# A change to a kernel

A Trainium2 kernel in raw Bass. Each change is traced through the code before it is run; then its result is given, and at the end why.

## The inputs

From the reference program:

~~~python
D_MODEL = 1024
BATCH = 1
SEQ = 512
DEPTH = 2
DEC_BATCH = 8
DEC_SEQ = 8
PAST_LEN = 256
PAGE_SIZE = 128
HEAD_DIM = 64
CONV_K = 4
RMS_EPS = 1e-6
MLP_HIDDEN = 4 * D_MODEL
QUERY_BLOCK = 128
N_AB = (DEPTH + 1) // 2
N_CD = DEPTH // 2
SSM_HEADS = D_MODEL // 64
SSM_HEAD_DIM = 64
SSM_INNER = SSM_HEADS * SSM_HEAD_DIM
SSM_GROUPS = 2
SSM_STATE = 128
SSM_CONV_DIM = SSM_INNER + 2 * SSM_GROUPS * SSM_STATE
SSM_CHUNK = 128
NSA_HEADS = D_MODEL // 64
NSA_KV_HEADS = 2
NSA_REP = NSA_HEADS // NSA_KV_HEADS
NSA_BLOCK = 64
NSA_TOPK = 16
NSA_WINDOW = 512
NSA_CMP_HIDDEN = 256
GDN_HEADS = D_MODEL // 128
GDN_HEAD_DIM = 128
GDN_WIDTH = GDN_HEADS * GDN_HEAD_DIM
GDN_CHUNK = 64
DIL_PATTERNS = ((128, 1), (512, 4), (2048, 16))
DIL_GROUPS = len(DIL_PATTERNS)
DIL_HEADS_PER_GROUP = 8
AB_IN = SSM_INNER + SSM_CONV_DIM + SSM_HEADS + NSA_HEADS * HEAD_DIM + 6 * NSA_KV_HEADS * HEAD_DIM + 3 * NSA_HEADS
AB_MIX = SSM_INNER + NSA_HEADS * HEAD_DIM
NEG = -1e30
~~~

The reference program's inputs, by name, type and shape:

~~~text
x_prompt: float32 [1, 512, 1024]
x_sample: float32 [8, 8, 1024]
cache_ssm_conv: float32 [1, 8, 3, 1536]
state_ssm: float32 [1, 8, 16, 64, 128]
cache_nsa_kv: float32 [1, 20, 128, 4, 2, 64]
cache_nsa_win_kv: float32 [1, 8, 256, 2, 2, 64]
cache_gdn_conv: float32 [1, 8, 3, 3072]
state_gdn: float32 [1, 8, 8, 128, 128]
cache_dil0_kv: float32 [1, 8, 128, 2, 8, 64]
cache_dil1_kv: float32 [1, 8, 256, 2, 8, 64]
cache_dil2_kv: float32 [1, 8, 256, 2, 8, 64]
page_table: int32 [8, 2]
norm_mix_pre: float32 [2, 1024]
norm_mix_post: float32 [2, 1024]
norm_mlp_pre: float32 [2, 1024]
norm_mlp_post: float32 [2, 1024]
mlp_w1: float32 [2, 1024, 4096]
mlp_w2: float32 [2, 4096, 1024]
ab_w_in: float32 [1, 1024, 4416]
ab_w_out: float32 [1, 2048, 1024]
ssm_conv_w: float32 [1, 4, 1536]
ssm_conv_b: float32 [1, 1536]
ssm_dt_bias: float32 [1, 16]
ssm_a_log: float32 [1, 16]
ssm_d: float32 [1, 16]
ssm_norm_w: float32 [1, 1024]
nsa_pe_k: float32 [1, 64, 64]
nsa_pe_v: float32 [1, 64, 64]
nsa_ck_w1: float32 [1, 4096, 256]
nsa_ck_w2: float32 [1, 256, 64]
nsa_cv_w1: float32 [1, 4096, 256]
nsa_cv_w2: float32 [1, 256, 64]
cd_w_in: float32 [1, 1024, 8720]
cd_w_out: float32 [1, 1536, 1024]
gdn_conv_w: float32 [1, 4, 3072]
gdn_dt_bias: float32 [1, 8]
gdn_a_log: float32 [1, 8]
gdn_norm_w: float32 [1, 128]
~~~

## The kernel

This version passes the check below. Parts that the changes do not touch are left out, as marked.

~~~python
from contextlib import ExitStack, contextmanager
import numpy as np
import concourse.bass as bass
from concourse import mybir
F32 = mybir.dt.float32
F32R = mybir.dt.float32r
I32 = mybir.dt.int32
ALU = mybir.AluOpType
ACT = mybir.ActivationFunctionType
AX = mybir.AxisListType
P = 128
D = 1024
# ... lines 13 to 18 left out
TOK = SEQ + TS
# ... lines 20 to 90 left out
    K.at = {}
# ... lines 92 to 157 left out
    K.chunks = plan
    K.end, K.split_at, K.split_chunks = [], [], []
# ... lines 160 to 166 left out
    K.hi_sent = K.lo_sent = 0
# ... lines 168 to 171 left out
    K.high_slot, K.high_free, held = [], [], {}
# ... lines 173 to 222 left out
def inv_rms(act, K, ss, n, summed, count, link):
    act.wait_ge(summed, count)
    act.activation(ss, ss, ACT.Ln, scale=1.0 / n, bias=K.eps[0:ss.shape[0], :]).then_inc(link, 1)
    act.wait_ge(link, 1)
    return act.activation(ss, ss, ACT.Exp, scale=-0.5)
def half_of(b):
    return slice(b * HALF, (b + 1) * HALF)
def first_norm(nc, K, HW):
    XS = K.YT[:, 0:KT, :].rearrange("p k n -> p (k n)").rearrange("p (t d) -> p t d", t=TT)
    table = K.table
    with ExitStack() as ctx:
        SQ = ctx.enter_context(nc.sbuf_tensor("fn_sq", [P, 2, TOK], F32))
        SS = ctx.enter_context(nc.sbuf_tensor("fn_ss", [P, TOK], F32))
        RS = ctx.enter_context(nc.sbuf_tensor("fn_rs", [P, TOK], F32))
        with stage(nc, "small_turned", "small_out", "turned", "x_dve", "x_act", "sq_done", "added", "summed", "rs_link", "rs_done",
# ... lines 238 to 271 left out
            def _(act):
# ... lines 273 to 282 left out
                act.activation(in_halves(RS[:]), K.PS[:, 6:8, 0:HALF], ACT.Ln, scale=1.0 / D, bias=K.eps[:]).then_inc(rs_link, 1)
                act.wait_ge(rs_link, 1)
                act.activation(RS[:], RS[:], ACT.Exp, scale=-0.5).then_inc(rs_done, 1)
# ... lines 286 to 290 left out
            def _(dve):
# ... lines 292 to 310 left out
                for k in range(KT + 1):
                    if k < KT:
                        dve.scalar_tensor_tensor(K.HT[:, k, 0:TOK], K.XT[:, k, 0:TOK], K.normT[:, 0, k:k + 1], RS[:],
# ... lines 314 to 352 left out
def project(nc, K, name, units, masks=None, sync=None):
# ... lines 354 to 417 left out
def initialise(nc, K):
    with ExitStack() as ctx:
        def tmp(name, shape, dt=I32):
            return ctx.enter_context(nc.sbuf_tensor(name, shape, dt))
# ... lines 422 to 430 left out
        with stage(nc, "iota_done", "dve_link", "x_zero") as (block, iota_done, dve_link, x_zero):
# ... lines 432 to 445 left out
            def _(pool):
                pool.memset(K.eps[:], EPS).then_inc(x_zero, 1)
# ... lines 448 to 522 left out
class LevelMasks:
    def __init__(self, nc, ctx):
        self.diff, self.xr, self.fi, self.pi, self.t1, self.t2, self.lo = (
            ctx.enter_context(nc.sbuf_tensor(f"l_{n}", [P, P], I32)) for n in ("diff", "xr", "fi", "pi", "t1", "t2", "lo"))
# ... lines 527 to 541 left out
class DilatedMasks:
    def __init__(self, nc, ctx):
        def tmp(name, shape):
            return ctx.enter_context(nc.sbuf_tensor(f"j_{name}", shape, I32))
# ... lines 546 to 608 left out
def project_conv(nc, K, name, first, n_ch, HW, bias, SX, keep, work, RS=None):
# ... lines 610 to 615 left out
    before = K.end[first - 1] if first else 0
    last_chunk = first + n_ch // 2 - 1
    n_sums, pairs = (0, 4) if RS is None else (RS.shape[1], 3)
    with stage(nc, f"{name}_raw", f"{name}_kept", f"{name}_tap", f"{name}_conv",
# ... lines 620 to 631 left out
        def _(pe):
            for u in range(n_ch):
# ... lines 634 to 638 left out
                if 0 <= u - 4 < n_sums:
# ... lines 640 to 643 left out
                    pe.matmul(K.PS[:, 6, :], K.ones[:], RS[:, i, 0:SEQ], start=True, stop=True)
                    pe.matmul(K.PS[:, 7, 0:TS], K.ones[:], RS[:, i, SEQ:TOK], start=True, stop=True).then_inc(summed, 1)
# ... lines 646 to 650 left out
        def _(act):
            for u in range(n_ch):
# ... lines 653 to 664 left out
                if 0 <= u - 4 < n_sums:
                    act.wait_ge(summed, u - 3)
                    act.copy(RS[:, u - 4, 0:SEQ], K.PS[:, 6, :])
                    act.copy(RS[:, u - 4, SEQ:TOK], K.PS[:, 7, 0:TS]).then_inc(sum_kept, 1)
                if u >= 1:
                    silu(act, u - 1)
                if 0 <= u - 1 < n_sums:
                    act.wait_ge(silu_done, u)
                    act.activation(RS[:, u - 1, :], SX[:, u - 1, 0:TOK], ACT.Square).then_inc(squared, 1)
            silu(act, n_ch - 1)
        @block.vector
        def _(dve):
            dve.wait_ge(zeroed, 3)
            n = 0
            for u in range(n_ch):
# ... lines 680 to 687 left out
                for i in range(CONVK):
                    w = wT[:, u, i:i + 1]
                    xp, xs = XC[:, u % 2, i:i + SEQ], s[:, :, i:i + NS]
                    if i == 0:
                        if bias:
# ... lines 693 to 732 left out
def ssm(nc, K, HW):
    NCH = SCONV // P
    with ExitStack() as ctx:
        def sb(name, shape):
            return ctx.enter_context(nc.sbuf_tensor(name, shape, F32))
# ... lines 738 to 747 left out
        with ExitStack() as c2:
# ... lines 749 to 753 left out
            with stage(nc, "rows_in", "kept_turned", "kept_out", "padded", "dt_out", "dt_mm", "dve_link", "exp_in", "exp_out",
# ... lines 755 to 769 left out
                def _(act):
# ... lines 771 to 776 left out
                    act.activation(rowp[:, 0, :], rowp[:, 0, :], ACT.Exp).then_inc(exp_out, 1)
                    act.wait_ge(exp_in, 1)
                    act.activation(sm[0][:], sm[0][:], ACT.Exp, scale=-1.0).then_inc(exp_out, 1)
                    split_high(K, act, K.at["dt"] + 1)
                    act.wait_ge(cum_out, 1)
                    act.activation(lf, lf, ACT.Exp).then_inc(exp_out, 1)
                    act.activation(ef, af, ACT.Exp).then_inc(exp_out, 1)
# ... lines 784 to 821 left out
def ssd_tiles(nc, K, SX, Y, dt, la, dlast, acs, eacs, rowp, h0a):
    with ExitStack() as ctx:
        def sb(name, shape):
            return ctx.enter_context(nc.sbuf_tensor(name, shape, F32))
# ... lines 826 to 839 left out
        with ExitStack() as c2:
# ... lines 841 to 844 left out
            with stage(nc, "tr_done", "x_copied", "ul_ready", "yd_ready", "tok_ready", "cb_done", "cb_masked", "r_done", "r_read",
# ... lines 846 to 955 left out
                def _(act):
# ... lines 957 to 962 left out
                    def exps(t, hq):
# ... lines 964 to 966 left out
                        act.activation(m, m, ACT.Exp, scale=-1.0).then_inc(m_exp, 1)
                    def decay_masks(t):
                        for hq in range(4):
# ... lines 970 to 974 left out
                            for e in range(4):
                                h = 4 * hq + e
                                act.activation(M[:, t % 2, h, :], R[:, e, :], ACT.Relu, scale=-1.0, bias=acs[:, t, h:h + 1])
                            act.activation(ehl[:, t % 2, 4 * hq:4 * hq + 4], R[:, :, P - 1], ACT.Exp).then_inc(r_read, 1)
# ... lines 979 to 1040 left out
def ssd_sample(nc, K, Y, la, eacs, xdw, Btok, H, tmp, h0T, CTm, low, h0, request_state):
    HP = SH // 2
    GROUPS = 4
    with ExitStack() as ctx:
# ... lines 1045 to 1049 left out
        with stage(nc, "lax_ready", "bm_ready", "turned", "t_copied", "yoff_done", "cd_mm", "cd_ready", "s_mm", "s_read",
# ... lines 1051 to 1056 left out
            def _(act):
                for b in range(NB):
# ... lines 1059 to 1062 left out
                    if b == 0:
                        act.wait_ge(cd_mm, 1)
                        act.activation(cdv[:].rearrange("p q b -> p (q b)"), K.PS[:, 6, 0:HP * NB],
                                       ACT.Exp).then_inc(cd_ready, 1)
# ... lines 1067 to 1242 left out
def nsa(nc, K):
    with ExitStack() as ctx:
        def sb(name, shape):
            return ctx.enter_context(nc.sbuf_tensor(name, shape, F32))
# ... lines 1247 to 1313 left out
def nsa_compress(nc, K, chunk, rows, pe_rows, w2, QT, KV, KTT, KCT, VC, VCZ, PCT, GT):
# ... lines 1315 to 1328 left out
    with stage(nc, "pe_turned", "k_turned", "k_copied", "turned", "t_copied", "hid_silu", "hid_turned", "hid_copied", "out_mm",
# ... lines 1330 to 1336 left out
        def _(act):
# ... lines 1338 to 1342 left out
            act.activation(flat, flat, ACT.Exp, scale=SCALE).then_inc(exp_done, 1)
# ... lines 1344 to 1471 left out
def nsa_prompt(nc, K, QT, KV, KTT, VCZ, PCT, GT, VC, GS):
    units = [(m, i, j) for m in range(REP) for i in range(NT) for j in range(2)]
    N = len(units)
    with ExitStack() as ctx:
        def sb(name, shape):
            return ctx.enter_context(nc.sbuf_tensor(name, shape, F32))
# ... lines 1478 to 1482 left out
        with stage(nc, "s_mm", "nm_ready", "exp_done", "r_ready", "p_even", "p_odd", "turned", "t_act", "t_dve", "pv_done",
# ... lines 1484 to 1519 left out
            def _(pe):
# ... lines 1521 to 1557 left out
                for s in range(N + 3):
                    if s < N:
                        scores(s)
                    if 2 <= s < N + 2:
# ... lines 1562 to 1565 left out
            def _(act):
# ... lines 1567 to 1572 left out
                for u in range(N):
# ... lines 1574 to 1579 left out
                    for g in range(2):
                        act.wait_ge(nm_ready, 2 * u + g + 1)
                        act.activation(E[:, u % 3, g, 0:L], E[:, u % 3, g, 0:L], ACT.Exp, scale=-1.0,
                                       bias=mx[:, u % 3, g:g + 1], accum_out=sm[:, u % 3, g:g + 1]).then_inc(exp_done, 1)
                for u in range(N - 3, N):
                    evacuate(u)
            @block.gpsimd
            def _(pool):
                for u in range(N):
# ... lines 1589 to 1601 left out
            def _(dve):
# ... lines 1603 to 1630 left out
                for s in range(N + 3):
                    if s >= 3:
                        evacuate(s - 3)
                    if s < N:
                        front(s)
                    if 1 <= s <= N:
# ... lines 1637 to 1640 left out
def nsa_sample(nc, K, KV, KTT, KCT, GS):
# ... lines 1642 to 1645 left out
    with ExitStack() as ctx:
        def sb(name, shape):
            return ctx.enter_context(nc.sbuf_tensor(name, shape, F32))
# ... lines 1649 to 1658 left out
        with stage(nc, "k_turned", "k_copied", "c_mm", "c_ready", "c_exp", "s_mm", "nm_ready", "exp_done", "p_ready",
# ... lines 1660 to 1724 left out
            def _(act):
# ... lines 1726 to 1731 left out
                for b in range(NB):
# ... lines 1733 to 1736 left out
                    for j in range(2):
                        act.wait_ge(nm_ready, 2 * b + j + 1)
                        act.activation(E[:, b % 4, cols[j]], E[:, b % 4, cols[j]], ACT.Exp, scale=-1.0, bias=mx[:, b, j:j + 1],
                                       accum_out=sm[:, b, j:j + 1]).then_inc(exp_done, 1)
                    if b == 0:
                        act.wait_ge(c_ready, 1)
                        act.activation(Pc[:], Pc[:], ACT.Exp, scale=SCALE).then_inc(c_exp, 1)
# ... lines 1744 to 1812 left out
def chain_rms(K, act, C, b, n):
    rs = K.PS[:, C.bank + b, 0:HALF]
    act.wait_ge(C.ones, n)
    act.activation(rs, rs, ACT.Ln, scale=1.0 / D, bias=K.eps[:]).then_inc(C.link, 1)
    act.wait_ge(C.link, n)
    act.activation(rs, rs, ACT.Exp, scale=-0.5).then_inc(C.rs, 1)
def chain_rms_both(K, act, C):
    rs = [K.PS[:, C.bank + b, 0:HALF] for b in range(2)]
    for b in range(2):
        act.wait_ge(C.ones, 2 + b)
        act.activation(rs[b], rs[b], ACT.Ln, scale=1.0 / D, bias=K.eps[:]).then_inc(C.link, 1)
    act.wait_ge(C.link, 3)
    for b in range(2):
        act.activation(rs[b], rs[b], ACT.Exp, scale=-0.5).then_inc(C.rs, 1)
def chain_x(K, dve, C, b, ks, n=None):
# ... lines 1828 to 1870 left out
def half_product(K, pe, out, wh, wl, c, b, C=None):
# ... lines 1872 to 1894 left out
def layer_tail(nc, K, layer, parts):
# ... lines 1896 to 1899 left out
    before = K.end[mix - 1]
# ... lines 1901 to 1909 left out
    with ExitStack() as ctx:
        def sb(name, shape, dt=F32):
            return ctx.enter_context(nc.sbuf_tensor(f"lt{layer}_{name}", shape, dt))
# ... lines 1913 to 1915 left out
        K.WX = sb("WX", [P, 2, KT * CW], F32R)
        AH, ACC = high_low("AH", [P, NA, TOK])
        SQ1 = sb("SQ1", [P, 2, 2, HALF])
        K.SS1, K.SS2 = sb("SS1", [P, 2, HALF]), sb("SS2", [P, 2, HALF])
        K.SQ2 = sb("SQ2", [P, 4, HALF])
# ... lines 1921 to 2298 left out
def gdn(nc, K):
    with ExitStack() as ctx:
        def sb(name, shape):
            return ctx.enter_context(nc.sbuf_tensor(name, shape, F32))
# ... lines 2303 to 2309 left out
        HH = GH // 2
        for p in range(2):
            with ExitStack() as c2:
                SX = c2.enter_context(nc.sbuf_tensor(f"g_SX{p}", [P, 3 * HH, TP], F32))
                cols = gdn_cols(p)
                with ExitStack() as c3:
                    keep = c3.enter_context(nc.sbuf_tensor(f"g_keep{p}", [P, 12, 27], F32))
                    RS = c3.enter_context(nc.sbuf_tensor(f"g_RS{p}", [P, 2 * HH, TOK], F32))
                    project_conv(nc, K, f"gconv{p}", K.at["gconv"] + 6 * p, 12, HW[:, p], False, SX, keep, high, RS)
                    gdn_l2norm(nc, K, SX, RS, HH, keep, rows, cols, C, gates_and_betas(high), HH * p)
# ... lines 2320 to 2325 left out
def gdn_scalars(nc, K, chunk, C, HW):
    U = TT * GH
    with ExitStack() as ctx:
        def sb(name, shape):
            return ctx.enter_context(nc.sbuf_tensor(name, shape, F32))
# ... lines 2331 to 2338 left out
        with stage(nc, "rows_in", "conv_in", "conv_turned", "padded", "ba_out", "ba_turned", "exp_in", "exp_out", "g_ready", "cum_mm",
# ... lines 2340 to 2349 left out
                pool.memset(BAT[:, TOK:TP], 0.0).then_inc(padded, 1)
                masks.draw(pool)
                split_low(K, pool, chunk + 1)
            @block.scalar
            def _(act):
                split_high(K, act, chunk)
                act.dma_start(rowp[:, 0, :], K.gdn_a_log[0].partition_broadcast(P)).then_inc(rows_in, 16)
                act.dma_start(rowp[:, 1, :], K.gdn_dt_bias[0].partition_broadcast(P)).then_inc(rows_in, 16)
                act.dma_start(C.nw[:], K.gdn_norm_w[0].unsqueeze(1), allow_slow_non_contiguous=True).then_inc(rows_in, 16)
                act.wait_ge(K.mm, K.end[chunk])
                act.copy(in_halves(BAT[:, 0:TOK]), K.PS[0:2 * GH, 0:2, 0:HALF]).then_inc(ba_out, 1)
                act.wait_ge(ba_turned, 1)
                act.activation(C.beta[:], K.PS[:, 2, 0:2 * U].rearrange("p (t c) -> p t c", t=TT)[:, :, 0:GH],
                               ACT.Sigmoid).then_inc(exp_out, 1)
                act.wait_ge(rows_in, 48)
                act.activation(rowp[:, 0, :], rowp[:, 0, :], ACT.Exp).then_inc(exp_out, 1)
                act.wait_ge(exp_in, 1)
                act.activation(sm[0][:], sm[0][:], ACT.Exp, scale=-1.0).then_inc(exp_out, 1)
                split_high(K, act, chunk + 1)
                act.wait_ge(cum_out, 1)
                act.activation(dlf, dlf, ACT.Exp).then_inc(exp_out, 1)
                act.activation(eg[:], gcf, ACT.Exp).then_inc(exp_out, 1)
            @block.tensor
            def _(pe):
                half_width_products(K, pe, split_wait(K, pe, chunk), 2 * GH, 0).then_inc(K.mm, 1)
                pe.wait_ge(ba_out, 1)
                pe.wait_ge(padded, 1)
                for t in range(TT):
                    last = pe.transpose(K.PS[:, 2, t * 16:(t + 1) * 16], BAT[:, t * P:(t + 1) * P], K.ident[0:16, 0:16])
                last.then_inc(ba_turned, 1)
                pe.wait_ge(conv_in, 16 * 12)
                for p in range(2):
                    last = turn_conv_rows(K, pe, rows[p], 5 + p, 12, n_rows)
                last.then_inc(conv_turned, 1)
                pe.wait_ge(g_ready, 1)
                for t in range(TT):
                    pe.matmul(K.PS[:, 3, t * GH:(t + 1) * GH], K.U5[:, t, :], C.g[:, t, :], start=True, stop=True)
                    last = pe.matmul(K.PS[:, 4, t * GH:(t + 1) * GH], K.ones[:] if t < NT else K.B8[:], C.g[:, t, :],
                                     start=True, stop=True)
                last.then_inc(cum_mm, 1)
            @block.vector
            def _(dve):
                masks.build(K, dve)
                do = Chain(dve, dve_link)
                dve.wait_ge(exp_out, 2)
                dve.wait_ge(ba_turned, 1)
                do(dve.tensor_tensor(C.g[:], K.PS[:, 2, 0:2 * U].rearrange("p (t c) -> p t c", t=TT)[:, :, GH:],
                                     bc(rowp[:, 1, :], 1, TT), ALU.add))
                dve.scalar_tensor_tensor(sm[0][:], gf, -1.0, gf, ALU.mult, ALU.max).then_inc(exp_in, 1)
                dve.wait_ge(exp_out, 3)
                log1p_series(do, dve, gf, sm[0][:], sm[1][:], sm[2][:])
                do(dve.tensor_tensor(C.g[:], C.g[:], bc(rowp[:, 0, :], 1, TT), ALU.mult))
                dve.tensor_scalar(gf, gf, -1.0, None, ALU.mult).then_inc(g_ready, 1)
                dve.wait_ge(conv_turned, 1)
                for p in range(2):
                    dve.tensor_copy(HW[:, p].rearrange("p c n -> p (c n)"), K.PS[:, 5 + p, 0:12 * n_rows])
                dve.wait_ge(cum_mm, 1)
                do(dve.tensor_copy(gcf, K.PS[:, 3, 0:U]))
                dve.tensor_tensor(dlf, K.PS[:, 4, 0:U], gcf, ALU.subtract).then_inc(cum_out, 1)
                dve.wait_ge(exp_out, 5)
                dve.tensor_tensor(bef, betaf, eg[:], ALU.mult)
def gates_and_betas(high):
    return [(high[:, (7 - 7 * a) * TP:(8 - 7 * a) * TP], high[:, (5 - 4 * a) * TP:(6 - 4 * a) * TP]) for a in range(2)]
def gdn_l2norm(nc, K, SX, RS, n_q, keep, rows, cols, C, first, h0):
    N = RS.shape[1]
    with stage(nc, "logged", "rs_ready", "used", "kept_turned", "kept_out") as (
            block, logged, rs_ready, used, kept_turned, kept_out):
        @block.sync
        def _(sp):
            sp.wait_ge(kept_out, 3)
            store_conv_state(K, sp, rows, K.o_gdn_conv_p[0], K.o_gdn_conv_s[0], cols)
        @block.tensor
        def _(pe):
            turn_kept(K, pe, keep, 12).then_inc(kept_turned, 1)
        @block.gpsimd
        def _(pool):
            for a, (gates, betas) in enumerate(first):
                g, b = (ap.rearrange("p (t n) -> p t n", n=P) for ap in (gates, betas))
                pool.tensor_tensor(g, K.U5, bc(C.g[:, :, h0 + a], 2, P), ALU.mult)
                pool.tensor_tensor(b, bc(K.ident[:], 1, TT), bc(C.beta[:, :, h0 + a], 2, P), ALU.mult)
# ... lines 2430 to 2436 stand in the diff
            for i in range(3):
                dve.tensor_copy(rows[0:27, 512 * i:512 * (i + 1)], K.PS[0:27, 5 + i, :]).then_inc(kept_out, 1)
            for i in range(N):
                x = SX[:, i, 0:TOK]
                dve.wait_ge(rs_ready, i // 2 + 1)
                dve.scalar_tensor_tensor(x, x, P ** -0.5 if i < n_q else 1.0, RS[:, i, :], ALU.mult, ALU.mult).then_inc(used, 1)
def gdn_norm(nc, K, C, SX, high, N, h0):
    tiles = [SX[:, i, 0:TOK] for i in range(N)]
    ys = [K.YT[:, h0 + i, 0:TOK] for i in range(N)]
    RS = high[:, 0:N * TOK].rearrange("p (s n) -> p s n", s=N)
    with stage(nc, "squared", "summed", "logged", "rs_ready", "gated", "used") as (
            block, squared, summed, logged, rs_ready, gated, used):
        @block.sync
        def _(sp):
            sp.wait_ge(K.state_out, 16 * K.n_state_out)
        @block.tensor
        def _(pe):
            for i in range(N):
                pe.wait_ge(squared, i + 1)
                pe.matmul(K.PS[:, i, :], K.ones[:], RS[:, i, 0:SEQ], start=True, stop=True)
                pe.matmul(K.PS[:, 4, i * TS:(i + 1) * TS], K.ones[:], RS[:, i, SEQ:TOK], start=True, stop=True).then_inc(summed, 1)
        @block.scalar
        def _(act):
            for i in range(N):
                act.activation(RS[:, i, :], tiles[i], ACT.Square).then_inc(squared, 1)
            act.wait_ge(summed, N)
            act.activation(RS[:, :, 0:SEQ], K.PS[:, 0:N, :], ACT.Ln, scale=1.0 / P, bias=K.eps[:])
            act.activation(RS[:, :, SEQ:TOK], K.PS[:, 4, 0:N * TS].rearrange("p (s n) -> p s n", s=N), ACT.Ln,
                           scale=1.0 / P, bias=K.eps[:]).then_inc(logged, 1)
            act.wait_ge(logged, 1)
            for i in range(N):
                act.activation(RS[:, i, :], RS[:, i, :], ACT.Exp, scale=-0.5).then_inc(rs_ready, 1)
        @block.vector
        def _(dve):
            for i in range(N):
                dve.scalar_tensor_tensor(ys[i], tiles[i], C.nw[:, 0:1], ys[i], ALU.mult, ALU.mult).then_inc(gated, 1)
            for i in range(N):
                dve.wait_ge(gated, i + 1)
                dve.wait_ge(rs_ready, i + 1)
                dve.tensor_tensor(ys[i], ys[i], RS[:, i, :], ALU.mult).then_inc(used, 1)
LEVELS = 7
def gdn_pair(nc, K, C, SX, bigs, S, pair, h_base):
    heads = (2 * pair, 2 * pair + 1)
    last_pair = 2 * pair + 2 == GH // 2
    B = []
    for a in range(2):
        b = Ctx()
        b.big = big = bigs[a]
        tiles = [big[:, i, :] for i in range(8)]
        b.XS, b.AL, b.TM, b.E, b.DT, b.LT, b.QKD, b.TT = tiles
        b.UG, b.IB = (b.TT, b.LT) if pair else gates_and_betas(bigs[0].rearrange("p s n -> p (s n)"))[a]
        b.VNm = big[0:TS, 0:2, :].rearrange("p s n -> p (s n)")[:, 0:NB * P].rearrange("p (b n) -> p b n", b=NB)
        b.VN4 = big[0:TS, 0:2, :].rearrange("p s n -> p (s n)")[:, NB * P:(NB + 1) * P]
        b.kbg = K.X[:, 3584 + TP * a:3584 + TP * (a + 1)]
        b.S = S[:, heads[a], :]
        b.S0 = K.X[:, 1536 + D * a:1536 + D * (a + 1)].rearrange("p (b n) -> p b n", b=NB)
        h = heads[a]
        b.q, b.k, b.v = SX[:, h, :], SX[:, 4 + h, :], SX[:, 8 + h, :]
        b.kdec, b.vb, b.w, b.qg, b.O = b.k, b.v, b.LT, b.DT, b.q
        b.h = h_base + h
        b.bank = 4 * a
        b.A = K.PSF[:, 2048 * a:2048 * a + TP]
        b.Bp = K.PSF[:, 2048 * a + 1024:2048 * a + 1024 + TP]
        B.append(b)
    def t5(ap):
        return ap.rearrange("p (t n) -> p t n", n=P)
    def tile_(ap, t):
        return ap[:, t * P:(t + 1) * P]
    KS = range(1, LEVELS)
    pe_steps = (["R", "BR", "kk", "qk", "ktok", "vtok", "turnT"]
                + [x for k in KS for x in [("X", k)] + ([("T", k - 1)] if k > 1 else []) + [("TX" if k < LEVELS - 1 else "TXT", k)]]
                + ["w"] + [x for t in range(NT) for x in (("vn", t), ("s", t))] + ["svn", "svt", "so", "ss"])
    act_steps = (["E", "DT", "vb", "TM"] + [("XS", k) for k in KS] + ["w"] + [("VN", t) for t in range(NT)]
                 + ["VT", "VN4", "O"])
    dve_steps = (["DT", "LT1", "LT", "QKD", "TT0", "tok"]
                 + [x for k in KS for x in ([("TM", k), ("TT", k)] if k < LEVELS - 1 else [("TT", k)])]
                 + [("S", t) for t in range(NT)] + ["VNm", "S0"])
    pool_steps = ["L0"] + [("AL", k) for k in KS] + ["qg"]
    at = [{s: i + 1 for i, s in enumerate(steps)} for steps in (pe_steps, act_steps, dve_steps, pool_steps)]
    PE, AC, DV, PO = at
    with stage(nc, "pe_0", "pe_1", "act_0", "act_1", "dve_0", "dve_1", "pool_0", "pool_1", "s0_in", "dve_link") as (
# ... lines 2518 to 2553 left out
        def _(act):
            for a, b in enumerate(B):
                act.wait_ge(dves[a], DV["DT"])
                act.activation(b.E, b.A, ACT.Exp).then_inc(acts[a], 1)
                act.activation(b.DT, b.DT, ACT.Exp).then_inc(acts[a], 1)
# ... lines 2559 to 2747 left out
def dilated(nc, K):
    HP = DH // 2
    with ExitStack() as ctx:
        def sb(name, shape):
            return ctx.enter_context(nc.sbuf_tensor(name, shape, F32))
        K.MS = sb("MS", [P, OLD])
        K.HM = sb("HM", [P, 2])
# ... lines 2755 to 2855 left out
def dilated_prompt_heads(nc, K, q_tiles, KD, V, spare):
    HP = DH // 2
    units = [(hp, i) for hp in range(HP) for i in range(NT)]
    N = len(units)
# ... lines 2860 to 2864 left out
    with ExitStack() as ctx:
        nm = ctx.enter_context(nc.sbuf_tensor("f_nm", [P, 3, 2], F32))
        sm = ctx.enter_context(nc.sbuf_tensor("f_sm", [P, 3, 2], F32))
# ... lines 2868 to 2870 left out
        first_turn = [next(t for t, (v, _, _) in enumerate(turns) if v == u) for u in range(N)] + [len(turns)]
        with stage(nc, "s_near", "s_mm", "nm_ready", "exp_done", "p_ready", "turned", "t_out", "pv_done", "y_out",
# ... lines 2873 to 2888 left out
            def _(pe):
# ... lines 2890 to 2927 left out
                for s in range(N + 2):
                    if s < N:
# ... lines 2930 to 2937 left out
            def _(act):
                def exponential(u, e):
                    n = len(keys(units[u][1])) * P
                    act.wait_ge(nm_ready, 2 * u + e + 1)
                    act.activation(SE[u % 3][:, e, 0:n], SE[u % 3][:, e, 0:n], ACT.Exp, scale=-1.0, bias=nm[:, u % 3, e:e + 1],
# ... lines 2943 to 2950 left out
                for s in range(N + 2):
# ... lines 2952 to 2955 left out
                    if s < N:
# ... lines 2957 to 2959 left out
                    if s < N:
                        exponential(s, 1)
            @block.vector
            def _(dve):
# ... lines 2964 to 2985 left out
                for s in range(N + 2):
                    if 1 <= s <= N:
                        back(s - 1, 0)
                        back(s - 1, 1)
                    if s < N:
# ... lines 2991 to 3006 left out
def dilated_sample(nc, K, q_tiles, KD, V, spare):
# ... lines 3008 to 3016 left out
    with ExitStack() as ctx:
        mx = ctx.enter_context(nc.sbuf_tensor("v_mx", [P, 2], F32))
        sm = ctx.enter_context(nc.sbuf_tensor("v_sm", [P, 2], F32))
        with stage(nc, "k_turned", "k_copied", "q_ready", "s_mm", "nm_ready", "exp_done", "p_ready", "turned", "t_copied", "tn_copied",
# ... lines 3021 to 3107 left out
            def _(act):
                for s in range(NB + 1):
# ... lines 3110 to 3122 left out
                    if s < NB:
                        act.wait_ge(nm_ready, s + 1)
                        act.activation(E[:, s % 2, :], E[:, s % 2, :], ACT.Exp, scale=SCALE, bias=mx[:, s % 2:s % 2 + 1],
# ... lines 3126 to 3184 left out
def build(nc, K, upto=99):
    SPENT.clear()
    with ExitStack() as ctx:
        def sb(name, shape, dt=F32):
            return ctx.enter_context(nc.sbuf_tensor(name, shape, dt))
        def sem(name):
            return ctx.enter_context(nc.semaphore(name))
        K.n_phys = K.nsa_kv.shape[1]
        K.PS = ctx.enter_context(nc.psum_tensor("PS", [P, 8, 512], F32))
        K.PSF = K.PS[:].rearrange("p b n -> p (b n)")
# ... lines 3195 to 3197 left out
        K.X = sb("X", [P, KT * TP])
        K.XT = K.X[:].rearrange("p (k n) -> p k n", k=KT)
        K.HF, K.HH = sb2("HH", [P, KT, TP])
        K.HT, K.HTr = sb2("HT", [P, KT, TP])
        K.YT, K.YTr = sb2("YT", [P, 16, TP])
        K.WR, K.WRr = sb2("WR", [P, RING, KT * CW])
        K.WH = sb("WH", [P, HIGHS, KT * CW], F32R)
        K.eps = sb("eps", [P, 1])
        K.normT = sb("normT", [P, 8, KT])
        K.ident, K.ones, K.B8, K.CM = (sb(n, [P, P]) for n in ("ident", "ones", "B8", "CM"))
        UN = sb("UN", [P, 2 * TT * P])
        K.U5, K.NM5 = (UN[:, i * TT * P:(i + 1) * TT * P].rearrange("p (t n) -> p t n", t=TT) for i in range(2))
        K.MJ = UN[:]
        K.CV, K.CN = sb("CV", [P, NT, NBLK]), sb("CN", [P, NT, NBLK])
        K.R8, K.SELH = sb("R8", [8, P]), sb("SELH", [P, NH])
        K.SELC, K.SELT = sb("SELC", [P, NB, TS]), sb("SELT", [P, NB])
        K.MO = sb("MO", [P, 3, 15, NS])
        K.w_landed = [sem(f"w_landed{i}") for i in range(RING)]
        K.x_in, K.small_in, K.past_in, K.kept, K.state_out, K.weights_in = (
            sem(n) for n in ("x_in", "small_in", "past_in", "kept", "state_out", "weights_in"))
        K.n_weights_in = 0
        K.mm, K.hi, K.lo = (sem(n) for n in ("mm", "hi", "lo"))
        K.keys_out = [sem(f"keys_out{i}") for i in range(4)]
        K.request_in = sem("request_in")
        K.h0_in = [sem(f"h0_in{i}") for i in range(2)]
        K.rows_in, K.mlp_in, K.gates_in = sem("rows_in"), sem("nsa_mlp_in"), sem("gates_in")
        K.old_keys, K.old_values = ([sem(f"old_{n}{i}") for i in range(3)] for n in ("keys", "values"))
        K.n_state_out, K.n_keys_out = 0, [0] * 4
        K.issued = 0
        plan_chunks(K)
        K.x_mid = nc.dram_tensor("x_mid", (P, KT, TOK), F32).ap()
        K.table = sb("table", [1, NB * PAGES], I32)
        K.table_in = sem("table_in")
        YTF = K.YT[:].rearrange("p k n -> p (k n)")
        K.conv_rows, K.norm_rows = YTF[:, KT * TP:KT * TP + SCONV], YTF[0:8 * KT, KT * TP + SCONV:KT * TP + SCONV + P]
# ... lines 3233 to 3282 left out
    K = Ctx()
# ... lines 3284 to 3287 left out
     K.gdn_dt_bias, K.gdn_a_log, K.gdn_norm_w) = (i[n] for n in _INS)
    K.dil = (d0, d1, d2)
# ... lines 3290 to 3292 left out
    K.o_dil_p, K.o_dil_s = (p0, p1, p2), (s0, s1, s2)
    K.past = nc.dram_tensor("past_rows", (NB, PAST, 4 * 2 * HD), F32).ap()
    K.gate_rows = nc.dram_tensor("gate_rows", (TS, 3 * NH), F32).ap()
# ... lines 3296 to 3298 left out
~~~

## The check

Each version is built for the chip and then run in the instruction-level simulator with its race detector on. The run must end, and the outputs must be finite and agree with the reference within bounds. A version can fail by a data race, a semaphore race, a deadlock, NaN or inf, wrong values, a read of memory that it has not written, or a refusal by the build. The simulator fills memory that was never written with NaN and refuses most reads of bytes that still belong to an earlier tile.

## Change 1, to the kernel above

~~~diff
--- before.py
+++ after.py
@@ -2430,7 +2430,10 @@
         @block.scalar
         def _(act):
             for i in range(0, N, 2):
-                act.activation(RS[:, i:i + 2, :], RS[:, i:i + 2, :], ACT.Abs_reciprocal_sqrt, scale=1.0, bias=K.eps[:]).then_inc(rs_ready, 1)
+                act.activation(RS[:, i:i + 2, :], RS[:, i:i + 2, :], ACT.Ln, scale=1.0, bias=K.eps[:]).then_inc(logged, 1)
+            for i in range(0, N, 2):
+                act.wait_ge(logged, i // 2 + 1)
+                act.activation(RS[:, i:i + 2, :], RS[:, i:i + 2, :], ACT.Exp, scale=-0.5).then_inc(rs_ready, 1)
         @block.vector
         def _(dve):
             dve.wait_ge(kept_turned, 1)
~~~

### Trace

1. The diff has one hunk, in the `@block.scalar` body of `gdn_l2norm`.
   - Removed: one `ACT.Abs_reciprocal_sqrt` per pair of rows, `RS[:, i:i + 2, :]` in place, with `.then_inc(rs_ready, 1)`.
   - Added, first loop: `ACT.Ln` on the same slices, with `bias=K.eps[:]` and `.then_inc(logged, 1)`.
   - Added, second loop: `act.wait_ge(logged, i // 2 + 1)`, then `ACT.Exp, scale=-0.5` in place, with `.then_inc(rs_ready, 1)`.
   - Touched: SBUF buffer `RS`, constant `K.eps`, semaphores `logged` and `rs_ready`. No PSUM, DMA or allocation changes.

2. Names and shapes. `logged` is already in the stage's list, `stage(nc, "logged", "rs_ready", "used", "kept_turned", "kept_out")`, and is unpacked in the same order. `RS` is allocated in `gdn` as `[P, 2 * HH, TOK]`, with `HH = GH // 2`. The inputs give 8 gdn heads, so `HH` is 4 and N is 8. `TOK` is 512 + 64 = 576. Each instruction covers [128, 2, 576] fp32, for i = 0, 2, 4, 6, so the last slice is 6:8 and ends exactly at N. Nothing new is allocated.

3. Count of `logged`. The Ln at i = 0, 2, 4, 6 raises it to 1, 2, 3, 4. The Exp waits are 1, 2, 3, 4. Can a wait stay unmet? All four Ln instructions stand ahead of the first wait in the scalar stream and none of them waits on `rs_ready` or on another engine inside the stage. The last wait, 4, is met by the Ln on rows 6 and 7. No cycle is formed.

4. Does each wait cover the right write? Exp on rows 0:2 reads what the Ln on rows 0:2 wrote. The Trainium skill's "PSUM — Partial Sum Buffer" page says that an increment attached to an engine instruction fires on its completion, and that the scalar queue is strict FIFO. Reaching 1 therefore needs the first Ln complete; reaching 3 needs Ln on rows 4:6 complete. One engine alone increments `logged`, in order, so no increment from elsewhere can stand in for the wanted one. Having already reached 4 when the first wait runs is harmless, since more data is then ready. The in-place read-after-write is closed by `act.wait_ge(logged, i // 2 + 1)`.

5. Consumers of `RS`. The vector engine runs `dve.wait_ge(rs_ready, i // 2 + 1)` for i = 0 to 7, giving waits 1, 1, 2, 2, 3, 3, 4, 4. `rs_ready` now comes only from Exp: 1 after rows 0:2, 2 after 2:4, 4 after 6:8. At i = 0 and 1 the reads are rows 0 and 1, both finished; at i = 4 and 5, wait 3 covers rows 4:6; at i = 7, wait 4 covers row 7. Could the vector engine read the logarithm instead of the result? Ln no longer touches `rs_ready`, so it cannot. Could a later scalar write hit a row being read? All Ln writes precede the Exp writes, each row's Exp is its last write, and the Exp slices are disjoint.

6. Is all of `RS` written before the first Ln? In `project_conv`, for u from 4 to 11 (`0 <= u - 4 < n_sums`, with `n_sums` = 8 and `n_ch` = 12), `act.copy(RS[:, u - 4, 0:SEQ], ...)` and the copy to `SEQ:TOK` fill rows 0 to 7 over columns 0:576. These writes are in the previous stage, on this same engine, and the removed instruction read the same bytes at the same place. What the end of a stage orders is in the left-out helper. At its own opening the first Ln has exactly the position the removed activation had, with the same operands, so it relies on no edge that the old one did not need.

7. Values. The old result is 1/sqrt(|s + eps|). The new one is exp(-0.5 · ln(s + eps)), the same quantity for s + eps > 0. Here s comes from `ACT.Square` outputs summed by a ones matmul, so it is not negative, and `K.eps` was set by `pool.memset(K.eps[:], EPS)`, whose EPS value is in a left-out line; a positive one makes the logarithm finite even for s = 0. Scale is 1.0 with no division by P, as before; `P ** -0.5` stays in the vector instruction. Is the second activation's missing bias a change? `out = func(scale * in + bias)` with no added offset is wanted, and `inv_rms` uses the same form.

8. Accuracy. An error in ln of a few ulp, halved, moves the result by around 1e-6 relative for the magnitudes here. The Trainium skill's "ScalarE: Activation LUTs" page gives exp up to 165 ULP, about 2e-5 relative, which is small. `first_norm`, `chain_rms` and `gdn_norm` use the identical Ln and Exp pair. Both functions are ordinary scalar activations on SBUF fp32, `bias` a `[128,1]` operand, so they are legal. The same page says the back end inserts table loads before activations that need them.

9. Neighbours. The pool writes `gates` and `betas` from `first`, which are slices of `high`; tensor writes `K.PS` banks for the kept rows. Neither is touched by the new instructions. The removed block took no wait with it.

10. Weighing. No fault appeared. The riskiest new access is the Exp in place over the Ln result, closed by `act.wait_ge(logged, i // 2 + 1)` with increments 1 to 4 on one engine. The forecast is that the check is passed.

Verdict before the run: it passes the check (chance of passing: 96 in 100).

### Result

The version passed the check. It also gave the right result on a Trainium2 chip.

## Why change 1 passed

A near version produced NaN or inf:

~~~text
NonfiniteError: PS has 8 nonfinite elements, 0.01220703125%
~~~

From that version to this one:

~~~diff
--- before.py
+++ after.py
@@ -2431,5 +2431,8 @@
         def _(act):
             for i in range(0, N, 2):
-                act.activation(RS[:, i:i + 2, :], RS[:, i:i + 2, :], ACT.Sqrt, scale=1.0, bias=K.eps[:]).then_inc(rs_ready, 1)
+                act.activation(RS[:, i:i + 2, :], RS[:, i:i + 2, :], ACT.Ln, scale=1.0, bias=K.eps[:]).then_inc(logged, 1)
+            for i in range(0, N, 2):
+                act.wait_ge(logged, i // 2 + 1)
+                act.activation(RS[:, i:i + 2, :], RS[:, i:i + 2, :], ACT.Exp, scale=-0.5).then_inc(rs_ready, 1)
         @block.vector
         def _(dve):
~~~

The change turns one activation into two, so the easiest break is the in-place hand-over. Exp reads `RS[:, i:i + 2, :]` after Ln has written it, and the vector engine must not read the logarithm. `act.wait_ge(logged, i // 2 + 1)` closes the first: only the four Ln instructions raise `logged`, in order, so the waits 1 to 4 each cover their own pair of rows. Moving `.then_inc(rs_ready, 1)` to Exp closes the second, since `dve.wait_ge(rs_ready, i // 2 + 1)` then passes only on finished rows.

The value must also be a reciprocal root: `scale=-0.5` gives exp(-0.5 · ln(s + eps)). The near version has a single `ACT.Sqrt` and signals `rs_ready` at once. The vector instruction multiplies by `RS[:, i, :]`, so the rows are scaled by the norm instead of divided by it. Nothing there is unordered; the value alone is wrong. The message reports 8 nonfinite elements in `PS`, the PSUM tensor. Likely the wrongly scaled rows grow in the later gdn matmuls until they overflow; the message names no instruction and that path is left out.

The rule that decides is from the code: the vector stage multiplies, so `RS` must hold the inverse root.

The trace in hindsight. The forecast was right. Steps 4 and 5 decided the ordering and step 7 the value. Recounted: N = 2 · 4 = 8 rows, four Ln increments, waits 1 to 4 on `logged`, vector waits 1, 1, 2, 2, 3, 3, 4, 4. 165 ULP of fp32 is about 2e-5, as step 8 says. Step 6 rested on the left-out stage helper and step 7 on the unseen `EPS`; the pass settles both for the simulator, and the right result on the chip agrees. The trace did not ask what a plain root would do in the vector multiply, which is what the near version shows.

When one activation is split into a Ln and Exp pair in place, check that the second waits until the first is complete (here on the first's increment), that the consumer's semaphore moves to the last write, and that the result is still the inverse root that the consumer multiplies by.
